# A change to a kernel

A Trainium2 kernel in raw Bass. Each change is traced through the code before it is run; then its result is given, and at the end why.

## The inputs

From the reference program:

~~~python
D_MODEL = 2048
BATCH = 1
SEQ = 256
DEPTH = 2
CHUNK = 64
N_MIXERS = 2
N_ATTN_LAYERS = (DEPTH + 1) // 2
N_SGU_LAYERS = DEPTH // 2
HEAD_DIM = 64
N_HEADS = D_MODEL // HEAD_DIM
N_KV_HEADS = 4
GROUP = N_HEADS // N_KV_HEADS
Q_WIDTH = N_HEADS * HEAD_DIM
KV_WIDTH = N_KV_HEADS * HEAD_DIM
QKV_WIDTH = Q_WIDTH + 2 * KV_WIDTH
WINDOW = 128
WINDOW_CHUNKS = WINDOW // CHUNK
BAND = WINDOW_CHUNKS * CHUNK
ROT_DIM = HEAD_DIM // 4
ROPE_THETA = 500000.0
NEG_INF = -1e30
SGU_BLOCK = 128
SGU_WIDTH = D_MODEL
SGU_GROUPS = 8
SGU_GROUP_DIM = SGU_WIDTH // SGU_GROUPS
D_FF = 4 * D_MODEL
NORM_EPS = 1e-6
POS_OFFSET_MAX = 65536
kernel_name = "hybrid_swa_sink_gmlp_trunk"
_drawn_inputs = setup_inputs
def setup_inputs(seed: int = 0) -> dict:
    key = jax.random.key(seed)
    ks = jax.random.split(key, 16)
    f32 = jnp.float32
    x = jax.random.normal(ks[0], (BATCH, SEQ, D_MODEL), f32)
    offsets = jax.random.randint(ks[1], (BATCH, 1), 0, POS_OFFSET_MAX, dtype=jnp.int32)
    positions = offsets + jnp.arange(SEQ, dtype=jnp.int32)[None, :]
    norm_gains = 1.0 + 0.05 * jax.random.normal(ks[2], (DEPTH, 4, D_MODEL), f32)
    attn_w_qkv = jax.random.normal(ks[3], (N_ATTN_LAYERS, D_MODEL, QKV_WIDTH), f32) * D_MODEL ** -0.5
    attn_w_o = jax.random.normal(ks[4], (N_ATTN_LAYERS, Q_WIDTH, D_MODEL), f32) * Q_WIDTH ** -0.5
    attn_sinks = jax.random.normal(ks[5], (N_ATTN_LAYERS, N_HEADS), f32)
    sgu_w_in = jax.random.normal(ks[6], (N_SGU_LAYERS, D_MODEL, 2 * SGU_WIDTH), f32) * D_MODEL ** -0.5
    sgu_ln_g = 1.0 + 0.05 * jax.random.normal(ks[7], (N_SGU_LAYERS, SGU_WIDTH), f32)
    sgu_ln_b = 0.02 * jax.random.normal(ks[8], (N_SGU_LAYERS, SGU_WIDTH), f32)
    sgu_w_s = jax.random.normal(ks[9], (N_SGU_LAYERS, SGU_GROUPS, SGU_BLOCK, SGU_BLOCK), f32) * SGU_BLOCK ** -0.5
    sgu_b_s = 0.1 * jax.random.normal(ks[10], (N_SGU_LAYERS, SGU_GROUPS, SGU_BLOCK), f32)
    sgu_w_out = jax.random.normal(ks[11], (N_SGU_LAYERS, SGU_WIDTH, D_MODEL), f32) * SGU_WIDTH ** -0.5
    mlp_w_up = jax.random.normal(ks[12], (DEPTH, D_MODEL, D_FF), f32) * D_MODEL ** -0.5
    mlp_w_down = jax.random.normal(ks[13], (DEPTH, D_FF, D_MODEL), f32) * D_FF ** -0.5
    return {"x": x, "positions": positions, "norm_gains": norm_gains,
            "attn_w_qkv": attn_w_qkv, "attn_w_o": attn_w_o, "attn_sinks": attn_sinks,
            "sgu_w_in": sgu_w_in, "sgu_ln_g": sgu_ln_g, "sgu_ln_b": sgu_ln_b,
            "sgu_w_s": sgu_w_s, "sgu_b_s": sgu_b_s, "sgu_w_out": sgu_w_out,
            "mlp_w_up": mlp_w_up, "mlp_w_down": mlp_w_down}
def setup_inputs(seed=0):
    import zlib
    import numpy as np
    out = dict(_drawn_inputs(seed))
    spreads = {}
    factors = {'attn_sinks': 6.809, 'sgu_ln_b': 5.769}
    for name, (base, spread) in spreads.items():
        noise = np.random.default_rng([zlib.crc32(name.encode()), seed]).standard_normal(out[name].shape)
        drawn = base * np.exp(spread * noise) if base else spread * noise
        out[name] = __import__('jax').numpy.asarray(drawn.astype(out[name].dtype))
    for name, factor in factors.items():
        out[name] = (out[name] * factor).astype(out[name].dtype)
    return out
~~~

## The kernel

This version passes the check below. Parts that the changes do not touch are left out, as marked.

~~~python
import math
from contextlib import ExitStack, contextmanager
import numpy as np
import concourse.bass as bass
from concourse import mybir
F32 = mybir.dt.float32
F32R = mybir.dt.float32r
I32 = mybir.dt.int32
ALU = mybir.AluOpType
ACT = mybir.ActivationFunctionType
AX_X = mybir.AxisListType.X
P = 128
SEQ = 256
TOK = SEQ // P
D = 2048
KB = D // P
COL = 512
NB = D // COL
SLAB_KB = 2
SLAB = SLAB_KB * COL
RAW_SLOTS = 4
SLOTS = 8
LEAD = 3
PAIRS = KB // SLAB_KB // 2
QUARTERS = 4
HEADS, HD, KVH = 32, 64, 4
GROUP = HEADS // KVH
PAIRED = GROUP // 2
CHUNK = 64
ROT = HD // 4
HALF = ROT // 2
THETA = 500000.0
SG = 8
# ... lines 34 to 40 stand in the diff
B_U, B_OUT = B_V + NB, B_V + 2 * NB
B_MLP1 = B_V + 3 * NB
BLOCKS = B_MLP1 + 2 * NB * QUARTERS
T_MLP0 = 2 * UNITS
T_V = T_MLP0 + 2 * NB * QUARTERS
T_U = T_V + UNITS
T_MLP1 = T_U + 2 * NB + UNITS
# ... lines 48 to 53 left out
class Chain:
    def __init__(self, eng, sem):
        self.eng, self.sem, self.n = eng, sem, 0
    def link(self, ins):
        self.n = self.n + 1
        ins.then_inc(self.sem, 1)
        self.eng.wait_ge(self.sem, self.n)
    @contextmanager
    def loop(self, start, end, links):
        before = self.n
# ... lines 64 to 67 left out
def trunk(nc, x, positions, gains, w_qkv, w_o, sinks, w_in, ln_g, ln_b, w_s, b_s, w_out, w_up, w_down, out):
    ctx = ExitStack()
    with ctx:
        def sb(name, shape, dt=F32):
            return ctx.enter_context(nc.sbuf_tensor(name, shape, dt))
# ... lines 73 to 78 left out
        a_hi = sb("a_hi", [P, KB, SEQ], F32R)
        a_lo = sb("a_lo", [P, KB, SEQ], F32R)
        b_hi = sb("b_hi", [P, KB, SEQ], F32R)
        b_lo = sb("b_lo", [P, KB, SEQ], F32R)
        w_raw = sb("w_raw", [P, RAW_SLOTS, SLAB])
        w_hi = sb("w_hi", [P, SLOTS, SLAB], F32R)
        w_lo = sb("w_lo", [P, SLOTS, SLAB], F32R)
        gain = sb("gain", [P, D])
        s = sb("s", [P, TOK, COL])
        work = sb("work", [P, 3072])
# ... lines 89 to 94 stand in the diff
        pre_ssq = sb("pre_ssq", [P, 2, TOK])
        sum_sq = sb("sum_sq", [P, TOK])
        mean_sq = sb("mean_sq", [P, TOK])
        root = sb("root", [P, TOK])
        r_in = sb("r_in", [P, TOK])
        r_out = sb("r_out", [P, TOK])
# ... lines 101 to 131 left out
        acc = [bank("acc0"), bank("acc1")]
        tb = [bank("t0"), bank("t1")]
# ... lines 134 to 137 left out
        x_landed = [sem(f"x_landed{i}") for i in range(NB)]
# ... lines 139 to 144 left out
        out_stored = sem("out_stored")
        consts_made = sem("consts_made")
        hi_made = sem("hi_made")
        lo_made = sem("lo_made")
        slab_used = sem("slab_used")
        half_done = sem("half_done")
        acc_free = sem("acc_free")
        t_filled = sem("t_filled")
        t_hi = sem("t_hi")
        t_lo = sem("t_lo")
        h_ready = sem("h_ready")
        squared = sem("squared")
        y_squared = sem("y_squared")
        y_scaled = sem("y_scaled")
        norm_sum = sem("norm_sum")
        norm_mean = sem("norm_mean")
        norm_root = sem("norm_root")
        norm_done = sem("norm_done")
# ... lines 163 to 187 left out
        out_ready = sem("out_ready")
        dve_chain = sem("dve_chain")
        block = ctx.enter_context(nc.Block())
        def at_least(eng, sem_, value):
            if not isinstance(value, int) or value > 0:
                eng.wait_ge(sem_, value)
        def product_done(eng, blk, t):
            if t == 0:
                eng.wait_ge(half_done, blk + 1)
            else:
                eng.wait_ge(slab_used, (blk + 1) * (2 * PAIRS))
# ... lines 199 to 203 left out
        def _(sp):
            def load_x(c):
                sp.dma_start(h[:, :, c * COL:(c + 1) * COL],
                             x[0].rearrange("(t p) n -> p t n", p=P)[:, :, c * COL:(c + 1) * COL]
                             ).then_inc(x_landed[c], 16)
# ... lines 209 to 234 left out
            with sp.Fori(0, NB) as j:
                load_block(j + B_V, w_in[0], j * COL + D)
            with sp.Fori(0, NB) as j:
                load_block(j + B_U, w_in[0], j * COL)
# ... lines 239 to 249 stand in the diff
            pool.wait_ge(consts_made, 1)
            nc.gpsimd.affine_select(out=ident[:, :], in_=ident[:, :], compare_op=ALU.not_equal, fill=1.0,
                                    base=0, pattern=[[-1, P]], channel_multiplier=1).then_inc(consts_made, 1)
# ... lines 253 to 255 left out
            def load_row(n, dst, row):
                pool.dma_start(dst, row.partition_broadcast(P)).then_inc(row_landed[n], 16)
            load_row(0, gain[:, :], gains[0, 1])
            pool.dma_start(bs_rows[:, :], b_s[0]).then_inc(ws_landed, 16)
            pool.wait_ge(y_scaled, 2 * NB)
# ... lines 261 to 263 left out
            pool.wait_ge(y_scaled, 4 * NB)
            load_row(2, gain[:, :], ln_g[0])
            pool.dma_start(ws_raw, w_s[0].rearrange("g i j -> i g j")).then_inc(ws_landed, 16)
            pool.wait_ge(normed, 2 * NB)
            load_row(4, gain[:, :], gains[1, 1])
            pool.wait_ge(y_scaled, 6 * NB)
# ... lines 270 to 328 stand in the diff
                for pair in range(PAIRS):
                    for half in range(TOK):
                        multiply(blk, x_hi, x_lo, pair, half)
# ... lines 332 to 369 left out
            def attend(g, in_o=False):
# ... lines 371 to 378 left out
                    hooks[2, 1] += [lambda: transpose_p(g, 1), lambda: weigh_v(g, 1),
                                    lambda: pe.wait_ge(o_lo, 2 * KVH)]
                else:
# ... lines 382 to 394 stand in the diff
                        plain_block(blk, a_hi, a_lo)
# ... lines 396 to 403 stand in the diff
                            pe.wait_ge(t_lo, q * (2 * NB) + (use0 + UNITS + 2 * NB))
                        for half in range(TOK):
                            multiply(blk, b_hi, b_lo, pair, half)
# ... lines 407 to 414 stand in the diff
            first_block(B_KV, 0, first_layer=True)
            def transpose_k(t):
                pe.wait_ge(rotated, 1)
# ... lines 418 to 421 left out
            plain_block(B_Q, a_hi, a_lo, {(0, 0): [lambda: transpose_k(0)], (0, 1): [lambda: transpose_k(1)]})
            pe.wait_ge(kt_copied, 2)
            with pe.Fori(0, KVH - 1) as g:
# ... lines 425 to 433 stand in the diff
            def transpose_ws():
                pe.wait_ge(ws_landed, 32)
                for g in range(SG):
# ... lines 437 to 439 left out
                nc.tensor.transpose(ob[0][:, 0:SG], bs_rows[:, :], ident[0:SG, 0:SG]).then_inc(small_filled, 1)
# ... lines 441 to 460 left out
                                                  (0, 1): [lambda: u_to_b(j - 1, 1)]})
            def gated_ready():
                pe.wait_ge(t_lo, T_U + 2 * NB)
# ... lines 464 to 472 stand in the diff
                for i in (2 * pair, 2 * pair + 1):
                    act.wait_ge(slab_landed[i % RAW_SLOTS],
                                blk * (32 * PAIRS // RAW_SLOTS) + 16 * (i // RAW_SLOTS + 1))
                    at_least(act, slab_used, blk * (2 * PAIRS) + (i + 1 - SLOTS))
                    nc.scalar.activation(w_hi[:, i % SLOTS, :], w_raw[:, i % RAW_SLOTS, :], ACT.Copy).then_inc(hi_made, 1)
# ... lines 478 to 534 stand in the diff
                return nc.scalar.activation(dst, acc[t][:, :], func, scale=r_in[:, t:t + 1])
            def square_y(blk, j, t, n):
                act.wait_ge(acc_free, blk * 2 + (t + 1))
                at_least(act, y_squared, j * TOK + (n + t))
                nc.scalar.activation(junk[:, :], y[:, t, bass.ds(j * COL, COL)], ACT.Square,
                                     accum_out=ssq[:, t, bass.ds(j, 1)]).then_inc(y_squared, 1)
            def product_to_y(base, j, n=None):
                for pair in range(PAIRS):
                    split_ahead(base + j, pair)
# ... lines 544 to 550 stand in the diff
                        n = q * (2 * NB) + j * 2 + (sq0 + t + 1)
                        read_out(blk, t, s[:, t, :], ACT.Relu).then_inc(acc_free, 1)
                        act.wait_ge(acc_free, blk * 2 + (t + 1))
# ... lines 554 to 557 left out
                def quarter(q, blk, first, last):
# ... lines 559 to 563 left out
                    if first:
                        act.wait_ge(norm_done, norms[0])
# ... lines 566 to 576 left out
                    if last:
                        for t in range(TOK):
                            square_y(blk + NB, 0, t, n)
# ... lines 580 to 586 stand in the diff
                quarter(0, base, True, False)
                with act.Fori(1, QUARTERS - 1) as q:
                    quarter(q, q * (2 * NB) + base, False, False)
# ... lines 590 to 598 left out
            nc.scalar.activation(gain_cols[:, :], sc[0][:, 0:P], ACT.Copy).then_inc(small_copied, 1)
            act.wait_ge(small_copied, 1)
            first_block(B_KV, 0, 0, layer0=True)
            act.wait_ge(norm_done, norms[0])
            for t in range(TOK):
                product_done(act, B_KV, t)
                once = acc[t][:, 0:256].rearrange("p (g d) -> p g d", g=KVH)
                nc.scalar.activation(k_sb[:, t, :].rearrange("p (g e d) -> p g e d", g=KVH, e=2),
                                     once.unsqueeze(2).to_broadcast([P, KVH, 2, HD]), ACT.Copy,
                                     scale=r_in[:, t:t + 1]).then_inc(qkv_evac, 1)
                nc.scalar.activation(v_band[:, 2 * t, :], acc[t][:, 256:512], ACT.Copy, scale=r_in[:, t:t + 1]
                                     ).then_inc(acc_free, 1)
            act.wait_ge(angles_made, 1)
            nc.scalar.activation(sincos[:, :, :, :], red[:, :, :, :], ACT.Sin).then_inc(sincos_made, 1)
            def q_evac(blk, t):
                read_out(blk, t, s[:, t, :], ACT.Copy).then_inc(acc_free, 1)
# ... lines 615 to 671 left out
            with act.Fori(0, KVH - 1) as g:
                attend(g + (B_Q + 1), g, True)
# ... lines 674 to 684 stand in the diff
                for t in range(TOK):
                    read_out(j + B_V, t, y[:, t, bass.ds(j * COL, COL)], ACT.Gelu_apprx_tanh).then_inc(acc_free, 1)
# ... lines 687 to 691 left out
            def u_evac(j):
                for t in range(TOK):
                    read_out(j + B_U, t, s[:, t, :], ACT.Gelu_apprx_tanh).then_inc(acc_free, 1)
# ... lines 695 to 697 left out
            for i in range(2):
                full = sc[i][:, :].rearrange("p (g n) -> p g n", g=4)
                nc.scalar.activation(wsT[0:CHUNK, 4 * i:4 * i + 4, :], full[0:CHUNK], ACT.Copy)
                nc.scalar.activation(wsT[CHUNK:P, 4 * i:4 * i + 4, CHUNK:P], full[CHUNK:P, :, CHUNK:P],
                                     ACT.Copy).then_inc(small_copied, 1)
            act.wait_ge(small_filled, 3)
            nc.scalar.activation(bs_cols[:, :], ob[0][:, 0:SG], ACT.Copy).then_inc(small_copied, 1)
# ... lines 705 to 716 left out
                split_s(t, 2 * (NB - 1) + T_U + t, 4 * (NB - 1))
            for pair in range(1, PAIRS):
# ... lines 719 to 729 stand in the diff
            link = chain.link
            norms, sums, squares, seen_h = [0], [0], [0], [0]
            def split_slabs(blk, pair):
                for i in (2 * pair, 2 * pair + 1):
                    dve.wait_ge(hi_made, blk * (2 * PAIRS) + (i + 1))
                    nc.vector.tensor_tensor(w_lo[:, i % SLOTS, :], w_raw[:, i % RAW_SLOTS, :],
                                            w_hi[:, i % SLOTS, :].bitcast(F32), ALU.subtract).then_inc(lo_made, 1)
# ... lines 737 to 806 stand in the diff
                nc.vector.tensor_tensor(dst, dst, gain[:, bass.ds(j * COL, COL)], ALU.mult).then_inc(y_scaled, 1)
            def product_to_y(blk0, j, add, n=None):
                for pair in range(PAIRS):
                    split_ahead(blk0 + j, pair)
                to_y(blk0 + j, j, add)
# ... lines 812 to 831 stand in the diff
                def quarter(q, blk, first, last):
                    if first:
                        first_block(blk, use0, 4 * layer + 2)
                    else:
                        for pair in range(PAIRS):
                            split_ahead(blk, pair)
                    with dve.Fori(1, NB) as j:
                        split_ahead(blk + j, 0)
                        up_splits(q, j - 1)
                        for pair in range(1, PAIRS):
                            split_ahead(blk + j, pair)
                    split_ahead(blk + NB, 0)
                    up_splits(q, NB - 1)
                    for pair in range(1, PAIRS):
                        split_ahead(blk + NB, pair)
                    to_y(blk + NB, 0, not first)
# ... lines 848 to 854 stand in the diff
                quarter(0, base, True, False)
                with dve.Fori(1, QUARTERS - 1) as q:
                    quarter(q, q * (2 * NB) + base, False, False)
                dve.wait_ge(row_landed[1 if layer == 0 else 5], 16)
                quarter(QUARTERS - 1, base + (QUARTERS - 1) * 2 * NB, False, True)
            def rotary_angles():
                dve.wait_ge(pos_landed, 16)
                dve.wait_ge(consts_made, 2 + HALF)
                link(nc.vector.tensor_copy(pos_f[:, :], pos_i[:, :]))
                for t in range(TOK):
                    last = nc.vector.tensor_scalar(ang[:, t, :], freq[:, :], pos_f[:, t:t + 1], None, ALU.mult)
                link(last)
                for i in range(2):
                    last = nc.vector.tensor_scalar(turns[:, i], ang[:, :, :], 1.0 / TWO_PI, 0.25 * i, ALU.mult, ALU.add)
                link(last)
                link(nc.vector.tensor_scalar(turns[:, :, :, :], turns[:, :, :, :], ROUNDER, None, ALU.add))
                link(nc.vector.tensor_scalar(turns[:, :, :, :], turns[:, :, :, :], ROUNDER, None, ALU.subtract))
                for n, part in enumerate((PI_1, PI_2, PI_3)):
                    for i in range(2):
                        last = nc.vector.scalar_tensor_tensor(
                            out=red[:, i], in0=turns[:, i], scalar=-part, in1=ang[:, :, :] if n == 0 else red[:, i],
                            op0=ALU.mult, op1=ALU.add)
                    link(last)
                link(nc.vector.tensor_scalar(red[:, 1], red[:, 1], math.pi / 2, None, ALU.add))
                nc.vector.tensor_scalar(red[:, :, :, :], red[:, :, :, :], PI_MAX, -PI_MAX, ALU.min, ALU.max
                                        ).then_inc(angles_made, 1)
                dve.wait_ge(sinks_landed, 32)
                link(nc.vector.tensor_scalar(neg_sink[:, :, :, :], sink_rows[:, :, :].rearrange("p (g a) e -> p g e a", a=2),
                                             -1.0, None, ALU.mult))
            dve.wait_ge(small_copied, 1)
            first_block(B_KV, 0, 0, layer0=True)
            def rotate(x, heads):
                t1, t2 = x[:, :, :, 0:HALF], x[:, :, :, HALF:ROT]
                sin, cos = (sincos[:, i].unsqueeze(2).to_broadcast([P, TOK, heads, HALF]) for i in range(2))
                part = [rot[:, i, :, 0:heads, :] for i in range(4)]
# ... lines 890 to 894 left out
                nc.vector.tensor_tensor(t2, part[2], part[3], ALU.add).then_inc(rotated, 1)
# ... lines 896 to 899 left out
            dve.wait_ge(acc_free, 2 * B_KV + 2)
# ... lines 901 to 904 left out
            def rotate_q(blk):
                dve.wait_ge(acc_free, blk * 2 + 2)
# ... lines 907 to 928 left out
            def normalise(g, half):
# ... lines 930 to 932 left out
                for i in range(2):
                    nk, _ = keys(2 * half + i)
                    p = probs[:, i, :].rearrange("p (m n) -> p m n", m=PAIRED)[:, :, 0:nk]
                    last = nc.vector.tensor_tensor(p, p, r_den[:, i, :].unsqueeze(2).to_broadcast([P, PAIRED, nk]),
                                                   ALU.mult)
                last.then_inc(probs_made, 1)
            def split_o(g, half):
                dve.wait_ge(o_hi, g * 2 + (half + 1))
                for i in range(2):
                    c = 2 * half + i
                    at = (slice(None), bass.ds(g * PAIRED, PAIRED), slice(c * CHUNK, (c + 1) * CHUNK))
                    last = nc.vector.tensor_tensor(b_lo[at], ob[i][:, 0:256].rearrange("p (h n) -> p h n", h=PAIRED),
# ... lines 945 to 968 left out
            attend(B_WO, KVH - 1, False)
            to_y(B_WO, 0, False)
# ... lines 971 to 978 stand in the diff
                    dve.wait_ge(acc_free, j * 2 + (2 * B_V + t + 1))
                    nc.vector.bn_stats(stats[:, t, bass.ds(j, 1), :].rearrange("p a n -> p (a n)"),
                                       y[:, t, bass.ds(j * COL, COL)]).then_inc(dve_chain, 1)
# ... lines 982 to 989 left out
                last = nc.vector.bn_aggr(moments[:, t, :], stats[:, t].rearrange("p j n -> p (j n)"))
            link(last)
# ... lines 992 to 998 stand in the diff
            def layer_norm(c):
                f = slice(c * COL, (c + 1) * COL)
# ... lines 1001 to 1004 left out
                for t in range(TOK):
                    last = nc.vector.tensor_tensor(y[:, t, f], y[:, t, f], gain[:, f], ALU.mult)
                link(last)
                for t in range(TOK):
                    nc.vector.tensor_tensor(y[:, t, f], y[:, t, f], lnb[:, f], ALU.add).then_inc(normed, 1)
# ... lines 1010 to 1017 left out
            def apply_gates(j):
                for t in range(TOK):
                    dve.wait_ge(acc_free, j * 2 + (2 * B_U + t + 1))
# ... lines 1021 to 1040 left out
            for pair in range(1, PAIRS):
                split_ahead(B_OUT, pair)
            to_y(B_OUT, 0, False)
# ... lines 1044 to 1058 stand in the diff
    import concourse.bacc as bacc
    from concourse.bass_utils import run_bass_kernel_spmd
    nc = bacc.Bacc("TRN2", target_bir_lowering=False, num_devices=1)
# ... lines 1062 to 1070 left out
~~~

## The check

Each version is built for the chip and then run in the instruction-level simulator with its race detector on. The run must end, and the outputs must be finite and agree with the reference within bounds. A version can fail by a data race, a semaphore race, a deadlock, NaN or inf, wrong values, a read of memory that it has not written, or a refusal by the build. The simulator fills memory that was never written with NaN and refuses most reads of bytes that still belong to an earlier tile.

## Change 1, to the kernel above

~~~diff
--- before.py
+++ after.py
@@ -34,7 +34,8 @@
 SGD = D // SG
 EPS = 1e-6
 SCALE = 1.0 / math.sqrt(HD)
-UNITS = D // 256
+UNIT = [(0, 0), (1, 0), (0, 1), (1, 1), (2, 0), (2, 1), (3, 0), (3, 1)]
+UNITS = len(UNIT)
 B_KV, B_Q, B_WO = 0, 1, 5
 B_MLP0 = B_WO + NB
 B_V = B_MLP0 + 2 * NB * QUARTERS
@@ -89,6 +90,7 @@
         ident = sb("ident", [P, P])
         gain_rows = sb("gain_rows", [P, P])
         gain_cols = sb("gain_cols", [P, 8 * KB])
+        warm = sb("warm", [P, 1])
         bs_rows = sb("bs_rows", [SG, P])
         bs_cols = sb("bs_cols", [P, SG])
         ssq = sb("ssq", [P, TOK, NB])
@@ -239,11 +241,12 @@
             with sp.Fori(0, NB) as j:
                 load_block(j + B_OUT, w_out[0], j * COL)
             load_mlp(B_MLP1, 1)
-            for c in range(NB):
-                sp.wait_ge(out_ready, c + 1)
-                sp.dma_start(out[0].rearrange("(t p) n -> p t n", p=P)[:, :, c * COL:(c + 1) * COL],
-                             h[:, :, c * COL:(c + 1) * COL]).then_inc(out_stored, 16)
-            sp.wait_ge(out_stored, 16 * NB)
+            for n in range(UNITS):
+                t, c = n // NB, n % NB
+                f = slice(c * COL, (c + 1) * COL)
+                sp.wait_ge(out_ready, n + 1)
+                sp.dma_start(out[0, t * P:(t + 1) * P, f], h[:, t, f]).then_inc(out_stored, 16)
+            sp.wait_ge(out_stored, 16 * UNITS)
         @block.gpsimd
         def _(pool):
             nc.gpsimd.memset(ident[:, :], 0.0).then_inc(consts_made, 1)
@@ -270,59 +273,65 @@
             load_row(5, gain[:, :], gains[1, 3])
         @block.tensor
         def _(pe):
-            def multiply(blk, x_hi, x_lo, pair, half):
-                if pair == 0:
-                    at_least(pe, acc_free, blk * 2 + (half - 1))
-                last = None
+            def multiply_slab(blk, x_hi, x_lo, i, t):
+                if i == 0:
+                    at_least(pe, acc_free, blk * 2 + (t - 1))
+                if t == 0:
+                    pe.wait_ge(lo_made, blk * (2 * PAIRS) + (i + 1))
+                for k in range(SLAB_KB):
+                    kb = i * SLAB_KB + k
+                    tok = slice(t * P, (t + 1) * P)
+                    col = slice(k * COL, (k + 1) * COL)
+                    w1, w2 = w_hi[:, i % SLOTS, col], w_lo[:, i % SLOTS, col]
+                    nc.tensor.matmul(acc[t][:, :], lhsT=x_hi[:, kb, tok], rhs=w1, start=(kb == 0), stop=False)
+                    nc.tensor.matmul(acc[t][:, :], lhsT=x_hi[:, kb, tok], rhs=w2, start=False, stop=False)
+                    last = nc.tensor.matmul(acc[t][:, :], lhsT=x_lo[:, kb, tok], rhs=w1,
+                                            start=False, stop=(kb == KB - 1))
+                if t == 1:
+                    last.then_inc(slab_used, 1)
+                elif i == 2 * PAIRS - 1:
+                    last.then_inc(half_done, 1)
+            def multiply(blk, x_hi, x_lo, pair, t):
                 for i in (2 * pair, 2 * pair + 1):
-                    if half == 0:
-                        pe.wait_ge(lo_made, blk * (2 * PAIRS) + (i + 1))
-                    for k in range(SLAB_KB):
-                        kb = i * SLAB_KB + k
-                        tok = slice(half * P, (half + 1) * P)
-                        col = slice(k * COL, (k + 1) * COL)
-                        w1, w2 = w_hi[:, i % SLOTS, col], w_lo[:, i % SLOTS, col]
-                        nc.tensor.matmul(acc[half][:, :], lhsT=x_hi[:, kb, tok], rhs=w1,
-                                         start=(kb == 0), stop=False)
-                        nc.tensor.matmul(acc[half][:, :], lhsT=x_hi[:, kb, tok], rhs=w2,
-                                         start=False, stop=False)
-                        last = nc.tensor.matmul(acc[half][:, :], lhsT=x_lo[:, kb, tok], rhs=w1,
-                                                start=False, stop=(kb == KB - 1))
-                    if half == 1 and i == 2 * pair:
-                        last.then_inc(slab_used, 1)
-                if half == 1:
-                    last.then_inc(slab_used, 1)
-                elif pair == PAIRS - 1:
-                    last.then_inc(half_done, 1)
+                    multiply_slab(blk, x_hi, x_lo, i, t)
             def transpose_s(t, use, ready, count):
                 pe.wait_ge(ready, count)
                 at_least(pe, t_lo, use - 1)
                 for k in range(4):
                     last = nc.tensor.transpose(tb[t][:, k * P:(k + 1) * P], s[:, t, k * P:(k + 1) * P], ident[:, :])
                 last.then_inc(t_filled, 1)
-            def transpose_unit(u, use0, first_layer=False):
+            def transpose_unit(n, use0, first_layer=False):
+                pair, t = UNIT[n]
                 if first_layer:
-                    if u % 2 == 0:
-                        pe.wait_ge(x_landed[u // 2], 16)
+                    pe.wait_ge(x_landed[pair], 16)
                 else:
-                    pe.wait_ge(h_ready, h_base[0] + u + 1)
-                at_least(pe, t_lo, use0 + u - 1)
-                for k in range(2):
+                    pe.wait_ge(h_ready, h_base[0] + n + 1)
+                at_least(pe, t_lo, use0 + n - 1)
+                for k in range(4):
+                    f = (4 * pair + k) * P
+                    last = nc.tensor.transpose(tb[n % 2][:, k * P:(k + 1) * P], h[:, t, f:f + P], ident[:, :])
+                last.then_inc(t_filled, 1)
+            def last_block(blk, use0=None):
+                for pair in (0, 1):
                     for t in range(TOK):
-                        at = (k * TOK + t) * P
-                        f = (2 * u + k) * P
-                        last = nc.tensor.transpose(tb[u % 2][:, at:at + P], h[:, t, f:f + P], ident[:, :])
-                last.then_inc(t_filled, 1)
+                        multiply(blk, b_hi, b_lo, pair, t)
+                for t in range(TOK):
+                    for i in range(4, 8):
+                        if t == 1 and i == 7 and use0 is not None:
+                            transpose_unit(0, use0)
+                        multiply_slab(blk, b_hi, b_lo, i, t)
             def first_block(blk, use0, first_layer=False):
-                transpose_unit(0, use0, first_layer)
-                transpose_unit(1, use0, first_layer)
-                for pair in range(PAIRS):
-                    pe.wait_ge(t_lo, use0 + 2 * pair + 2)
-                    multiply(blk, a_hi, a_lo, pair, 0)
-                    if pair < PAIRS - 1:
-                        transpose_unit(2 * pair + 2, use0, first_layer)
-                        transpose_unit(2 * pair + 3, use0, first_layer)
-                    multiply(blk, a_hi, a_lo, pair, 1)
+                if first_layer:
+                    transpose_unit(0, use0, True)
+                order = [(t, i) for t in range(TOK) for i in range(4)]
+                order += [(t, i) for pair in (2, 3) for t in range(TOK) for i in (2 * pair, 2 * pair + 1)]
+                units = {0: 1, 2: 2, 4: 3, 6: 4, 8: 5, 10: 6, 12: 7}
+                for step, (t, i) in enumerate(order):
+                    if i % 2 == 0:
+                        pe.wait_ge(t_lo, use0 + UNIT.index((i // 2, t)) + 1)
+                    multiply_slab(blk, a_hi, a_lo, i, t)
+                    if step in units:
+                        transpose_unit(units[step], use0, first_layer)
                 h_base[0] += 0 if first_layer else UNITS
             h_base = [0]
             def plain_block(blk, x_hi, x_lo, hooks=None):
@@ -382,13 +391,13 @@
                     hooks[3, 0] = [lambda: transpose_p(g, 1)]
                     hooks[3, 1] = [lambda: weigh_v(g, 1)]
                 return hooks
-            def mlp(base, layer, use0):
+            def mlp(base, layer, use0, then):
                 def up_to_b(q, j, t):
                     use = q * (2 * NB) + j * 2 + (use0 + UNITS + t)
                     transpose_s(t, use, squared, q * (2 * NB) + j * 2 + (2 * NB * QUARTERS * layer + t + 1))
                 def both(q, j):
                     return {(0, 0): [lambda: up_to_b(q, j, 0)], (0, 1): [lambda: up_to_b(q, j, 1)]}
-                def quarter(q, blk, first):
+                def quarter(q, blk, first, then=None, last=False):
                     if first:
                         first_block(blk, use0)
                     else:
@@ -396,8 +405,10 @@
                     with pe.Fori(1, NB) as j:
                         plain_block(blk + j, a_hi, a_lo, both(q, j - 1))
                     down(q, blk + NB, 0, both(q, NB - 1))
-                    with pe.Fori(1, NB) as j:
+                    with pe.Fori(1, NB - 1 if last else NB) as j:
                         down(q, blk + (NB + j), j, None)
+                    if last:
+                        last_block(blk + 2 * NB - 1, then)
                 def down(q, blk, j, hooks):
                     for pair in range(PAIRS):
                         if hooks and pair == PAIRS - 1:
@@ -407,8 +418,9 @@
                             for step in (hooks or {}).get((pair, half), ()):
                                 step()
                 quarter(0, base, True)
-                with pe.Fori(1, QUARTERS) as q:
+                with pe.Fori(1, QUARTERS - 1) as q:
                     quarter(q, q * (2 * NB) + base, False)
+                quarter(QUARTERS - 1, base + (QUARTERS - 1) * 2 * NB, False, then, True)
             pe.wait_ge(consts_made, 2)
             pe.wait_ge(gains_landed, 16)
             nc.tensor.transpose(sc[0][:, 0:P], gain_rows[:, :], ident[:, :]).then_inc(small_filled, 1)
@@ -425,9 +437,10 @@
                 plain_block(g + (B_Q + 1), a_hi, a_lo, attend(g))
             pe.wait_ge(o_lo, 2 * (KVH - 1))
             plain_block(B_WO, b_hi, b_lo, attend(KVH - 1, in_o=True))
-            with pe.Fori(1, NB) as j:
+            with pe.Fori(1, NB - 1) as j:
                 plain_block(j + B_WO, b_hi, b_lo)
-            mlp(B_MLP0, 0, UNITS)
+            last_block(B_WO + NB - 1, UNITS)
+            mlp(B_MLP0, 0, UNITS, T_V)
             first_block(B_V, T_V)
             with pe.Fori(1, NB) as j:
                 plain_block(j + B_V, a_hi, a_lo)
@@ -464,9 +477,10 @@
             plain_block(B_OUT, b_hi, b_lo, {(0, 0): [lambda: u_to_b(NB - 1, 0)],
                                             (0, 1): [lambda: u_to_b(NB - 1, 1)],
                                             (2, 1): [gated_ready]})
-            with pe.Fori(1, NB) as j:
+            with pe.Fori(1, NB - 1) as j:
                 plain_block(j + B_OUT, b_hi, b_lo)
-            mlp(B_MLP1, 1, T_MLP1 - UNITS)
+            last_block(B_OUT + NB - 1, T_MLP1 - UNITS)
+            mlp(B_MLP1, 1, T_MLP1 - UNITS, None)
         @block.scalar
         def _(act):
             def split_slabs(blk, pair):
@@ -478,57 +492,61 @@
             def split_ahead(blk, pair):
                 if not (isinstance(blk, int) and blk == BLOCKS - 1 and pair + LEAD >= PAIRS):
                     split_slabs(*after_pair(blk, pair))
-            def split_unit(u, use0, norm):
-                act.wait_ge(t_filled, use0 + u + 1)
-                for k in range(2):
-                    kb = 2 * u + k
-                    at = k * SEQ
-                    last = nc.scalar.activation(a_hi[:, kb, :], tb[u % 2][:, at:at + SEQ], ACT.Copy,
-                                                scale=gain_cols[:, norm * KB + kb:norm * KB + kb + 1])
+            def split_unit(n, use0, norm):
+                pair, t = UNIT[n]
+                act.wait_ge(t_filled, use0 + n + 1)
+                for k in range(4):
+                    kb = 4 * pair + k
+                    last = nc.scalar.activation(a_hi[:, kb, t * P:(t + 1) * P], tb[n % 2][:, k * P:(k + 1) * P],
+                                                ACT.Copy, scale=gain_cols[:, norm * KB + kb:norm * KB + kb + 1])
                 last.then_inc(t_hi, 1)
             def split_s(t, use, kb0):
                 act.wait_ge(t_filled, use + 1)
                 nc.scalar.activation(b_hi[:, bass.ds(kb0, 4), t * P:(t + 1) * P],
                                      tb[t][:, :].rearrange("p (k n) -> p k n", k=4), ACT.Copy).then_inc(t_hi, 1)
-            def take_root():
+            def take_root(tok=slice(0, TOK)):
                 norms[0] += 1
                 act.wait_ge(norm_mean, norms[0])
-                nc.scalar.activation(root[:, :], mean_sq[:, :], ACT.Sqrt).then_inc(norm_root, 1)
+                nc.scalar.activation(root[:, tok], mean_sq[:, tok], ACT.Sqrt).then_inc(norm_root, 1)
             norms = [0]
             def square_h(t, part):
                 f = slice(part * D // 2, (part + 1) * D // 2)
                 nc.scalar.activation(b_hi[:, 8 * part + 4 * t:8 * part + 4 * t + 4, :].rearrange("p k n -> p (k n)"),
                                      h[:, t, f], ACT.Square, accum_out=pre_ssq[:, part, t:t + 1]).then_inc(norm_sum, 1)
-            def h_updated(layer0, part):
+            def first_block(blk, use0, norm, layer0=False):
+                h0 = h_seen[0]
+                h_seen[0] += 0 if layer0 else UNITS
+                def square(t, part):
+                    if layer0:
+                        for c in (2 * part, 2 * part + 1):
+                            act.wait_ge(x_landed[c], 16)
+                    else:
+                        act.wait_ge(h_ready, h0 + UNIT.index((2 * part + 1, t)) + 1)
+                    square_h(t, part)
                 if layer0:
-                    for c in (2 * part, 2 * part + 1):
-                        act.wait_ge(x_landed[c], 16)
+                    split_unit(0, use0, norm)
+                    split_slabs(0, 0)
+                    split_unit(1, use0, norm)
+                split_unit(2, use0, norm)
+                split_unit(3, use0, norm)
+                if layer0:
+                    split_slabs(0, 1)
+                    split_slabs(0, 2)
                 else:
-                    h_seen[0] += UNITS // 2
-                    act.wait_ge(h_ready, h_seen[0])
-            def first_block(blk, use0, norm, layer0=False):
-                split_unit(0, use0, norm)
-                split_unit(1, use0, norm)
-                if layer0:
-                    split_slabs(0, 0)
-                for pair in range(PAIRS):
-                    if pair < PAIRS - 1:
-                        split_unit(2 * pair + 2, use0, norm)
-                        split_unit(2 * pair + 3, use0, norm)
-                    if layer0 and pair == 0:
-                        for ahead in range(1, LEAD):
-                            split_slabs(0, ahead)
-                    split_ahead(blk, pair)
-                    if pair == 1:
-                        h_updated(layer0, 0)
-                        square_h(0, 0)
-                    if pair == 2:
-                        square_h(1, 0)
-                        h_updated(layer0, 1)
-                        square_h(0, 1)
-                    if pair == 3:
-                        square_h(1, 1)
-                        take_root()
+                    split_ahead(blk - 1, 3)
+                split_ahead(blk, 0)
+                split_unit(4, use0, norm)
+                square(0, 0)
+                split_ahead(blk, 1)
+                split_unit(5, use0, norm)
+                square(1, 0)
+                split_unit(6, use0, norm)
+                split_ahead(blk, 2)
+                square(0, 1)
+                split_unit(7, use0, norm)
+                square(1, 1)
+                take_root()
+                split_ahead(blk, 3)
             h_seen = [0]
             def read_out(blk, t, dst, func):
                 product_done(act, blk, t)
@@ -544,7 +562,18 @@
                 if n is not None:
                     for t in range(TOK):
                         square_y(base + j, j, t, n)
-            def mlp(base, layer, use0, n):
+            def last_block(blk, n, then=None):
+                for pair in range(PAIRS - 1):
+                    split_ahead(blk, pair)
+                square_y(blk, NB - 1, 0, n)
+                take_root(slice(0, 1))
+                if then:
+                    split_unit(0, *then)
+                square_y(blk, NB - 1, 1, n)
+                take_root(slice(1, 2))
+                if then:
+                    split_unit(1, *then)
+            def mlp(base, layer, use0, n, then):
                 sq0 = 2 * NB * QUARTERS * layer
                 def up_evac(q, blk, j):
                     for t in range(TOK):
@@ -580,7 +609,7 @@
                     if last:
                         with act.Fori(1, NB - 1) as j:
                             product_to_y(blk + NB, j, n)
-                        product_to_y(blk + NB, NB - 1, n)
+                        last_block(blk + 2 * NB - 1, n, then)
                     else:
                         with act.Fori(1, NB) as j:
                             product_to_y(blk + NB, j)
@@ -674,11 +703,11 @@
             attend(B_WO, KVH - 1, False)
             for t in range(TOK):
                 square_y(B_WO, 0, t, 0)
-            with act.Fori(1, NB) as j:
+            nc.scalar.activation(warm[:, :], ident[:, 0:1], ACT.Sqrt)
+            with act.Fori(1, NB - 1) as j:
                 product_to_y(B_WO, j, 0)
-            take_root()
-            mlp(B_MLP0, 0, UNITS, 2 * NB)
-            take_root()
+            last_block(B_WO + NB - 1, 0, (UNITS, 2))
+            mlp(B_MLP0, 0, UNITS, 2 * NB, (T_V, 4))
             first_block(B_V, T_V, 4)
             act.wait_ge(norm_done, norms[0])
             def v_evac(j):
@@ -719,11 +748,11 @@
                 split_ahead(B_OUT, pair)
             for t in range(TOK):
                 square_y(B_OUT, 0, t, 4 * NB)
-            with act.Fori(1, NB) as j:
+            nc.scalar.activation(warm[:, :], ident[:, 0:1], ACT.Sqrt)
+            with act.Fori(1, NB - 1) as j:
                 product_to_y(B_OUT, j, 4 * NB)
-            take_root()
-            mlp(B_MLP1, 1, T_MLP1 - UNITS, 6 * NB)
-            take_root()
+            last_block(B_OUT + NB - 1, 4 * NB, (T_MLP1 - UNITS, 6))
+            mlp(B_MLP1, 1, T_MLP1 - UNITS, 6 * NB, None)
         @block.vector
         def _(dve):
             chain = Chain(dve, dve_chain)
@@ -737,70 +766,79 @@
             def split_ahead(blk, pair):
                 if not (isinstance(blk, int) and blk == BLOCKS - 1 and pair + LEAD >= PAIRS):
                     split_slabs(*after_pair(blk, pair))
-            def split_unit(u, use0, norm):
-                dve.wait_ge(t_hi, use0 + u + 1)
-                for k in range(2):
-                    kb = 2 * u + k
+            def split_unit(n, use0, norm):
+                pair, t = UNIT[n]
+                dve.wait_ge(t_hi, use0 + n + 1)
+                for k in range(4):
+                    kb = 4 * pair + k
+                    tok = slice(t * P, (t + 1) * P)
                     last = nc.vector.scalar_tensor_tensor(
-                        out=a_lo[:, kb, :], in0=tb[u % 2][:, k * SEQ:(k + 1) * SEQ],
+                        out=a_lo[:, kb, tok], in0=tb[n % 2][:, k * P:(k + 1) * P],
                         scalar=gain_cols[:, norm * KB + kb:norm * KB + kb + 1],
-                        in1=a_hi[:, kb, :].bitcast(F32), op0=ALU.mult, op1=ALU.subtract)
+                        in1=a_hi[:, kb, tok].bitcast(F32), op0=ALU.mult, op1=ALU.subtract)
                 last.then_inc(t_lo, 1)
             def split_s(t, use, kb0):
                 dve.wait_ge(t_hi, use + 1)
                 at = (slice(None), bass.ds(kb0, 4), slice(t * P, (t + 1) * P))
                 nc.vector.tensor_tensor(b_lo[at], tb[t][:, :].rearrange("p (k n) -> p k n", k=4),
                                         b_hi[at].bitcast(F32), ALU.subtract).then_inc(t_lo, 1)
-            def update_h(u):
-                f = slice(u * 256, (u + 1) * 256)
-                for t in range(TOK):
-                    last = nc.vector.scalar_tensor_tensor(out=h[:, t, f], in0=y[:, t, f], scalar=r_out[:, t:t + 1],
-                                                          in1=h[:, t, f], op0=ALU.mult, op1=ALU.add)
-                last.then_inc(h_ready, 1)
-            def mean(sum_):
+            def update_h(n, done=h_ready):
+                pair, t = UNIT[n]
+                f = slice(pair * COL, (pair + 1) * COL)
+                nc.vector.scalar_tensor_tensor(out=h[:, t, f], in0=y[:, t, f], scalar=r_out[:, t:t + 1],
+                                               in1=h[:, t, f], op0=ALU.mult, op1=ALU.add).then_inc(done, 1)
+            def mean(tok=slice(0, TOK)):
                 norms[0] += 1
-                nc.vector.tensor_scalar(mean_sq[:, :], sum_, 1.0 / D, EPS, ALU.mult, ALU.add).then_inc(norm_mean, 1)
-            def inverse(dst):
+                nc.vector.tensor_scalar(mean_sq[:, tok], sum_sq[:, tok], 1.0 / D, EPS, ALU.mult, ALU.add
+                                        ).then_inc(norm_mean, 1)
+            def inverse(dst, tok=slice(0, TOK)):
                 dve.wait_ge(norm_root, norms[0])
-                nc.vector.reciprocal(dst, root[:, :]).then_inc(norm_done, 1)
+                nc.vector.reciprocal(dst[:, tok], root[:, tok]).then_inc(norm_done, 1)
             def first_block(blk, use0, norm, layer0=False):
-                def update(u):
-                    if not layer0 and u < UNITS:
-                        update_h(u)
-                if not layer0:
-                    dve.wait_ge(norm_done, norms[0])
-                update(0)
-                update(1)
-                for u in range(2):
-                    update(u + 2)
-                    split_unit(u, use0, norm)
+                def update(n):
+                    if not layer0:
+                        update_h(n)
                 if layer0:
+                    split_unit(0, use0, norm)
                     split_slabs(0, 0)
-                for pair in range(PAIRS):
-                    if pair < PAIRS - 1:
-                        for u in (2 * pair + 2, 2 * pair + 3):
-                            update(u + 2)
-                            split_unit(u, use0, norm)
-                    if layer0 and pair == 0:
-                        for ahead in range(1, LEAD):
-                            split_slabs(0, ahead)
-                    split_ahead(blk, pair)
-                    if pair == 2 and layer0:
-                        rotary_angles()
-                    if pair == PAIRS - 1:
-                        sums[0] += 2 * TOK
-                        dve.wait_ge(norm_sum, sums[0])
-                        link(nc.vector.tensor_tensor(sum_sq[:, :], pre_ssq[:, 0, :], pre_ssq[:, 1, :], ALU.add))
-                        mean(sum_sq[:, :])
-                        inverse(r_in[:, :])
+                    split_unit(1, use0, norm)
+                update(3)
+                split_unit(2, use0, norm)
+                split_unit(3, use0, norm)
+                if layer0:
+                    split_slabs(0, 1)
+                    split_slabs(0, 2)
+                else:
+                    split_ahead(blk - 1, 3)
+                split_ahead(blk, 0)
+                update(4)
+                split_unit(4, use0, norm)
+                update(5)
+                split_ahead(blk, 1)
+                split_unit(5, use0, norm)
+                update(6)
+                update(7)
+                split_unit(6, use0, norm)
+                split_ahead(blk, 2)
+                split_unit(7, use0, norm)
+                if layer0:
+                    rotary_angles()
+                sums[0] += 2 * TOK
+                dve.wait_ge(norm_sum, sums[0])
+                link(nc.vector.tensor_tensor(sum_sq[:, :], pre_ssq[:, 0, :], pre_ssq[:, 1, :], ALU.add))
+                mean()
+                inverse(r_in)
+                split_ahead(blk, 3)
+            def tile_to_y(blk, j, add, t):
+                dst = y[:, t, bass.ds(j * COL, COL)]
+                product_done(dve, blk, t)
+                if add:
+                    nc.vector.tensor_tensor(dst, acc[t][:, :], dst, ALU.add).then_inc(acc_free, 1)
+                else:
+                    nc.vector.tensor_copy(dst, acc[t][:, :]).then_inc(acc_free, 1)
             def to_y(blk, j, add):
                 for t in range(TOK):
-                    dst = y[:, t, bass.ds(j * COL, COL)]
-                    product_done(dve, blk, t)
-                    if add:
-                        nc.vector.tensor_tensor(dst, acc[t][:, :], dst, ALU.add).then_inc(acc_free, 1)
-                    else:
-                        nc.vector.tensor_copy(dst, acc[t][:, :]).then_inc(acc_free, 1)
+                    tile_to_y(blk, j, add, t)
             def scale_y(j, t, n):
                 dst = y[:, t, bass.ds(j * COL, COL)]
                 dve.wait_ge(y_squared, j * TOK + (n + t + 1))
@@ -812,20 +850,34 @@
                 if n is not None:
                     for t in range(TOK):
                         scale_y(j, t, n)
-            def finish_y(blk0, add, n):
+            def finish_y(blk0, add, n, then=None):
                 with dve.Fori(1, NB - 1) as j:
                     product_to_y(blk0, j, add, n)
-                for pair in range(PAIRS):
-                    split_ahead(blk0 + NB - 1, pair)
-                to_y(blk0 + NB - 1, NB - 1, add)
-                scale_y(NB - 1, 0, n)
-                dve.wait_ge(y_squared, n + 2 * NB)
-                link(nc.vector.tensor_reduce(sum_sq[:, :], ssq[:, :, :], AX_X, ALU.add))
-                mean(sum_sq[:, :])
-                scale_y(NB - 1, 1, n)
-                inverse(r_out[:, :])
-                dve.wait_ge(y_scaled, n + 2 * NB)
-            def mlp(base, layer, use0, n):
+                blk = blk0 + NB - 1
+                for pair in range(PAIRS - 1):
+                    split_ahead(blk, pair)
+                for t in range(TOK):
+                    tok = slice(t, t + 1)
+                    if t == 1 and then:
+                        split_unit(0, *then)
+                    tile_to_y(blk, NB - 1, add, t)
+                    dve.wait_ge(y_squared, n + 2 * (NB - 1) + t + 1)
+                    link(nc.vector.tensor_reduce(sum_sq[:, tok], ssq[:, t, :], AX_X, ALU.add))
+                    mean(tok)
+                    scale_y(NB - 1, t, n)
+                    inverse(r_out, tok)
+                    dve.wait_ge(norm_done, norms[0])
+                    dve.wait_ge(y_scaled, n + 2 * (NB - 1) + t + 1)
+                    if not then:
+                        for pair in range(PAIRS):
+                            update_h(UNIT.index((pair, t)), out_ready)
+                    elif t == 0:
+                        update_h(0)
+                        update_h(1)
+                    else:
+                        update_h(2)
+                        split_unit(1, *then)
+            def mlp(base, layer, use0, n, then):
                 def up_splits(q, j):
                     for t in range(TOK):
                         split_s(t, q * (2 * NB) + j * 2 + (use0 + UNITS + t), j * 4)
@@ -848,7 +900,7 @@
                     if last:
                         for t in range(TOK):
                             scale_y(0, t, n)
-                        finish_y(blk + NB, True, n)
+                        finish_y(blk + NB, True, n, then)
                     else:
                         with dve.Fori(1, NB) as j:
                             product_to_y(blk + NB, j, not first)
@@ -971,8 +1023,8 @@
             dve.wait_ge(row_landed[0], 16)
             for t in range(TOK):
                 scale_y(0, t, 0)
-            finish_y(B_WO, False, 0)
-            mlp(B_MLP0, 0, UNITS, 2 * NB)
+            finish_y(B_WO, False, 0, (UNITS, 2))
+            mlp(B_MLP0, 0, UNITS, 2 * NB, (T_V, 4))
             first_block(B_V, T_V, 4)
             def v_stats(j):
                 for t in range(TOK):
@@ -992,7 +1044,7 @@
             norms[0] += 1
             nc.vector.tensor_scalar(mean_sq[:, :], moments[:, :, 1], EPS, None, ALU.add).then_inc(norm_mean, 1)
             split_ahead(B_U, 0)
-            inverse(r_out[:, :])
+            inverse(r_out)
             dve.wait_ge(norm_done, norms[0])
             dve.wait_ge(row_landed[2], 16)
             dve.wait_ge(row_landed[3], 16)
@@ -1044,15 +1096,8 @@
             dve.wait_ge(row_landed[4], 16)
             for t in range(TOK):
                 scale_y(0, t, 4 * NB)
-            finish_y(B_OUT, False, 4 * NB)
-            mlp(B_MLP1, 1, T_MLP1 - UNITS, 6 * NB)
-            dve.wait_ge(norm_done, norms[0])
-            for c in range(NB):
-                f = slice(c * COL, (c + 1) * COL)
-                for t in range(TOK):
-                    last = nc.vector.scalar_tensor_tensor(out=h[:, t, f], in0=y[:, t, f], scalar=r_out[:, t:t + 1],
-                                                          in1=h[:, t, f], op0=ALU.mult, op1=ALU.add)
-                last.then_inc(out_ready, 1)
+            finish_y(B_OUT, False, 4 * NB, (T_MLP1 - UNITS, 6))
+            mlp(B_MLP1, 1, T_MLP1 - UNITS, 6 * NB, None)
 INS = ("x", "positions", "norm_gains", "attn_w_qkv", "attn_w_o", "attn_sinks", "sgu_w_in", "sgu_ln_g", "sgu_ln_b",
        "sgu_w_s", "sgu_b_s", "sgu_w_out", "mlp_w_up", "mlp_w_down")
 def kernel(**inputs):
~~~

### Trace

1. The hunks, in the diff's order.
 - Constants: `UNIT` table of (pair, t); `UNITS` stays 8.
 - `warm` [P,1] in SBUF.
 - SP: eight stores on `out_ready`, `out_stored` to 16*8.
 - PE: `multiply_slab`, a new `transpose_unit` (4 blocks of one t into `tb[n % 2]`), `last_block`, and a reordered `first_block`; waits on `lo_made`, `t_lo`, `h_ready`, `acc_free`.
 - PE `mlp`: last quarter peeled out, `last_block` added.
 - ACT: `split_unit`, `take_root(tok)`, `first_block` reordered, `last_block`, dummy Sqrt into `warm`.
 - DVE: `split_unit`, `update_h(n, done)`, `mean`/`inverse` by column, `first_block`, `tile_to_y`, `finish_y`; the tail that raised `out_ready` is removed.

2. Constants. `UNITS` was 2048 // 256 = 8 and is `len(UNIT)` = 8, so `T_MLP0`, `T_V` and `T_U` keep their values. Unit (pair, t) holds kb 4*pair..4*pair+3, and slab i holds kb 2i, 2i+1, so `UNIT.index((i // 2, t))` names the unit that slab i reads for half t. Consistent.

3. Output stores. Does `out_ready` n+1 match tile n? With `then` None, DVE runs t=0 pairs 0..3 (increments 1..4), then t=1 (5..8). SP takes t = n // 4, c = n % 4: n=0 is (0,0), n=4 is (1,0), n=7 is (1,3). Every store follows its own `update_h`. Closed.

4. `last_block` hand-over. PE does pairs 0,1 for both halves, then t=0 slabs 4..7 (`half_done` at i=7), then t=1 slabs 4..6, unit 0's transpose, slab 7.
 - Can the transpose wait on something behind slab 7? It needs `h_ready` from `update_h(0)`: DVE `tile_to_y` t=0 (`half_done` only), the ACT square, `mean(0:1)`, ACT root, `inverse`, update. None needs t=1.
 - ACT then does `split_unit(0)`, DVE its low half, then t=1. At the `B_MLP0` and `B_OUT` hand-overs, `tb[0]`'s earlier use is covered by `t_lo >= use0 - 1`.
 - Unit 1 is transposed after step 0 of the next `first_block`, which needs `t_lo` of unit 0 and `acc_free >= 2*blk - 1`; both are met. No cycle.

5. Norm counters. Each finish makes two `mean` and two `take_root` calls; `first_block` makes one of each. `norms` agrees on both engines, and columns 0 and 1 of `mean_sq`, `root`, `r_out` are disjoint. For n=0, t=0, the wait is `y_squared >= 7`: six from j=0..2 and the new one. Right.

6. `first_block`, ordinary call. The PE order by step is: 0..3 are t=0 slabs 0..3; 4..7 are t=1 slabs 0..3; 8,9 are t=0 slabs 4,5; 10,11 t=1; 12,13 t=0 slabs 6,7; 14,15 t=1. Units 1..7 are transposed after steps 0, 2, 4, 6, 8, 10, 12.
 - Slabs 0..3 of blk were split by `split_ahead(blk-1, 1)` and `(blk-1, 2)` inside the finish, so steps 0..7 need no later split.
 - Slabs 4,5 come from `split_ahead(blk - 1, 3)`, 6,7 from `split_ahead(blk, 0)`, both before unit 4, which is the first unit after step 6.
 - `split_ahead(blk, 1)` needs `slab_used` of slabs 0,1, given at steps 4,5, which need only units 0 and 2. Later trips follow likewise.
 - `square_h` overwrites `b_hi`, which `last_block` reads; it follows `split_unit(4)`, whose `t_filled` comes after PE step 6. MATMULs complete in program order (the Trainium skill, TensorE: Matmul & The Clock Gate). Closed.

7. `first_block` with layer0, blk 0, use0 0. Here no earlier block has split slabs, so the question is whether slabs 2,3 are split before PE needs them.
 - ACT order: `split_unit(0)`, `split_slabs(0, 0)` (slabs 0,1), `split_unit(1)`, `split_unit(2)`, `split_unit(3)`, then `split_slabs(0, 1)` (slabs 2,3) and `split_slabs(0, 2)`.
 - DVE has the same order; `update` does nothing.
 - PE: unit 0 up front. Step 0 waits `t_lo >= 1` and `lo_made >= 1`; unit 1 is transposed. Step 1 waits `lo_made >= 2`, met by pair 0. Step 2 is (t=0, i=2): `t_lo >= 2` is met after DVE `split_unit(1)`; then `pe.wait_ge(lo_made, blk * (2 * PAIRS) + (i + 1))` asks for 3.
 - At that point `lo_made` is 2. The third increment is DVE `split_slabs(0, 1)`, which stands behind DVE `split_unit(2)`, waiting `t_hi >= 3`. That comes from ACT `split_unit(2)`, waiting `t_filled >= 3`.
 - The third `t_filled` is unit 2's transpose, and `units = {0: 1, 2: 2, ...}` puts it after step 2's matmuls on PE. PE is stopped at step 2's `lo_made` wait.

8. Could anything break that loop? The removed code transposed units 0 and 1, then multiplied pair 0's t=0 half, then transposed 2 and 3 before any slab of pair 1, so its splits of pairs 1 and 2 could follow units 2 and 3. In the new PE order, slab 2 comes before unit 2. The omitted lines are unchanged, and pairs 1 and 2 of block 0 were split inside `first_block` before, so no omitted line supplies them. `slab_landed` and `slab_used` are not involved: `i + 1 - SLOTS` is negative for block 0. No timing changes this, because each engine's instruction stream passes its waits in order.

9. Remaining places. `warm` is written from `ident`, which is filled long before, and nothing reads it. The [P,1] reduce of `ssq[:, t, :]` into `sum_sq[:, tok]` is a free-axis reduction, legal on VectorE.

10. Forecast. The ordinary blocks and the finish chain trace through without a cycle. The very first block does not: PE waits for slab 2's low part, DVE and ACT wait for unit 2's transpose, and that transpose sits behind PE's wait. The cycle is on every schedule and precedes any output, so the run is expected to stop in a deadlock.

Verdict before the run: it deadlocks (chance of passing: 3 in 100).

### Result

The version deadlocked.

~~~text
DeadlockException: Deadlock detected!
simulate(): machine quiescent with 41 timeline(s) still parked — deadlock:
  core 0 I-1196: parked on SemWait { wait: SyncWait { sync_type: semaphore, id: 131, ant_name: Some("y_scaled"), wait_mode: sem_ge_imm, wait_value: Some(8), wait_reg: None }, receive_overhead_ns: 8 }
  core 0 I-1238: parked on SemWait { wait: SyncWait { sync_type: semaphore, id: 121, ant_name: Some("lo_made"), wait_mode: sem_ge_imm, wait_value: Some(3), wait_reg: None }, receive_overhead_ns: 29 }
  core 0 I-65: parked on SemWait { wait: SyncWait { sync_type: semaphore, id: 121, ant_name: Some("lo_made"), wait_mode: sem_ge_imm, wait_value: Some(3), wait_reg: None }, receive_overhead_ns: 0 }
  core 0 I-6696: parked on SemWait { wait: SyncWait { sync_type: semaphore, id: 125, ant_name: Some("t_filled"), wait_mode: sem_ge_imm, wait_value: Some(3), wait_reg: None }, receive_overhead_ns: 8 }
[cut]
~~~

## Trying a fix

Step 7 found this: one `lo_made` wanting 3 is PE's slab 2 wait, `t_filled` wanting 3 is ACT's `split_unit(2)`. Both engines must split slabs 2 and 3 before unit 2. That keeps PE's new order; the cut list's `y_scaled` 8 is downstream.

~~~diff
--- before.py
+++ after.py
@@ -528,8 +528,8 @@
                     split_slabs(0, 0)
                     split_unit(1, use0, norm)
+                    split_slabs(0, 1)
                 split_unit(2, use0, norm)
                 split_unit(3, use0, norm)
                 if layer0:
-                    split_slabs(0, 1)
                     split_slabs(0, 2)
                 else:
@@ -803,9 +803,9 @@
                     split_slabs(0, 0)
                     split_unit(1, use0, norm)
+                    split_slabs(0, 1)
                 update(3)
                 split_unit(2, use0, norm)
                 split_unit(3, use0, norm)
                 if layer0:
-                    split_slabs(0, 1)
                     split_slabs(0, 2)
                 else:
~~~

`lo_made` now reaches 4 after units 0 and 1 alone, so PE passes steps 2 and 3 and transposes unit 2. Slabs 4 to 7 are split before unit 4, which PE transposes after step 6, and those steps need only slabs 0 to 3. Counts and slots are unchanged. The remaining risk is a fault in the later hand-overs that the first block hid; their printed waits trace through, so a pass is more likely than not. Chance of passing: 84 in 100.

The patched version passed the check.

The run confirms that the patched version passes in the simulator; it was not run on a chip. The patch cures the cycle. In block 0, units 2 and 3 now queue behind slabs 2 and 3 on ACT and DVE. "must split slabs 2 and 3 before unit 2" holds for slab 2; slab 3 is due before unit 3, as PE transposes unit 2 before step 3. The forecast's slabs 6 and 7 rest on the left-out `after_pair`.

## Why change 1 failed

The rule comes from the code: each engine meets its waits in stream order, so a ring of such waits blocks every schedule. Before the change, PE transposed units 2 and 3 before multiplying any slab of pair 1, which protected the order of splits. A chip would hang too, though this was not run: the Trainium skill's page Debugging Trainium Hangs names unsatisfiable semaphore waits as a cause.

The trace in hindsight. The forecast before the change's run was right. Step 7 decided it, and step 8's conclusion that nothing breaks the loop holds.

Step 6 is false in "which need only units 0 and 2": step 4 waits `t_lo` >= `use0` + 3 and step 5 stands behind it, so units 0, 1 and 2 must all be split.

Step 8 is false in "`i + 1 - SLOTS` is negative for block 0": at i = 7 it is 0. For slabs 2 to 5 it runs from -5 to -2, and `at_least` skips all of these.

Step 6's slab assignments rest on `after_pair`, whose lines are left out. The failing run settles only the cycle in block 0; the patched version's run bears out that the ordinary blocks and the output stores end.

To carry over. When a change reorders one engine's first block, replay that block alone, where no earlier block has prefetched: for each wait, check that its producer on the other engines does not stand behind something the waiting engine issues later.
